# A change to a kernel

A Trainium2 kernel in Tile. Each change is traced through the code before it is run; then its result is given, and at the end why.

## The inputs

From the reference program:

~~~python
D_MODEL = 1024
BATCH = 1
SEQ = 256
DEPTH = 2
CTX_LEN = 256
GRID_W = 64
CONV_DIM = 512
CONV_K = 31
NA_HEADS = 8
HEAD_DIM = 64
NA_DIM = NA_HEADS * HEAD_DIM
NA_KH_MAX = 8
NA_KW = 16
ROPE_THETA = 10000.0
FFN_DIM = 2816
FFN_CONV_K = 3
N_BRANCH = 2
EPS = 1e-6
GLU_END = 2 * CONV_DIM
QKV_END = GLU_END + 3 * NA_DIM
IN_DIM = QKV_END + N_BRANCH * D_MODEL
kernel_name = "hybrid_conformer_natten_dit_trunk"
_drawn_inputs = setup_inputs
def setup_inputs(seed: int = 0) -> dict:
    key = jax.random.key(seed)
    ks = jax.random.split(key, 24)
    n = jax.random.normal
    f32 = jnp.float32
    D = D_MODEL
    return {
        "x": n(ks[0], (BATCH, SEQ, D), f32),
        "c": n(ks[1], (BATCH, D), f32),
        "ctx": n(ks[2], (BATCH, CTX_LEN, D), f32),
        "c_ctx": n(ks[3], (D,), f32),
        "w_ada": n(ks[4], (DEPTH, D, 6 * D), f32) * (0.5 * D ** -0.5),
        "b_ada": n(ks[5], (DEPTH, 6 * D), f32) * 0.02,
        "norm1_g": 1.0 + 0.02 * n(ks[6], (DEPTH, D), f32),
        "w_in": n(ks[7], (DEPTH, D, IN_DIM), f32) * D ** -0.5,
        "conv_dw": n(ks[8], (DEPTH, CONV_K, CONV_DIM), f32) * CONV_K ** -0.5,
        "conv_dw_b": n(ks[9], (DEPTH, CONV_DIM), f32) * 0.02,
        "conv_ln_g": 1.0 + 0.02 * n(ks[10], (DEPTH, CONV_DIM), f32),
        "conv_ln_b": n(ks[11], (DEPTH, CONV_DIM), f32) * 0.02,
        "w_conv_out": n(ks[12], (DEPTH, CONV_DIM, D), f32) * CONV_DIM ** -0.5,
        "na_rpb": n(ks[13], (DEPTH, NA_HEADS, 2 * NA_KH_MAX - 1, 2 * NA_KW - 1), f32) * 0.1,
        "w_na_out": n(ks[14], (DEPTH, NA_DIM, D), f32) * NA_DIM ** -0.5,
        "w_out": n(ks[15], (DEPTH, D, D), f32) * D ** -0.5,
        "norm2_g": 1.0 + 0.02 * n(ks[16], (DEPTH, D), f32),
        "w_up": n(ks[17], (DEPTH, D, 2 * FFN_DIM), f32) * D ** -0.5,
        "ffn_dw": n(ks[18], (DEPTH, FFN_CONV_K, 2 * FFN_DIM), f32) * FFN_CONV_K ** -0.5,
        "ffn_dw_b": n(ks[19], (DEPTH, 2 * FFN_DIM), f32) * 0.02,
        "w_down": n(ks[20], (DEPTH, FFN_DIM, D), f32) * FFN_DIM ** -0.5,
        "final_norm_g": 1.0 + 0.02 * n(ks[21], (D,), f32),
    }
def setup_inputs(seed=0):
    import zlib
    import numpy as np
    out = dict(_drawn_inputs(seed))
    spreads = {}
    factors = {'norm1_g': 8.0,
     'conv_dw_b': 8.0,
     'conv_ln_g': 8.0,
     'conv_ln_b': 8.0,
     'na_rpb': 8.0,
     'norm2_g': 6.84,
     'ffn_dw_b': 7.105,
     'final_norm_g': 2.748}
    for name, (base, spread) in spreads.items():
        noise = np.random.default_rng([zlib.crc32(name.encode()), seed]).standard_normal(out[name].shape)
        drawn = base * np.exp(spread * noise) if base else spread * noise
        out[name] = jnp.asarray(drawn.astype(out[name].dtype))
    for name, factor in factors.items():
        out[name] = (out[name] * factor).astype(out[name].dtype)
    return out
~~~

## The kernel

This version passes the check below.

~~~python
from contextlib import ExitStack
import concourse.bass as bass
import concourse.tile as tile
from concourse import mybir
from concourse._compat import with_exitstack
from concourse.masks import make_identity
F32 = mybir.dt.float32
F32R = mybir.dt.float32r
AF = mybir.ActivationFunctionType
ALU = mybir.AluOpType
AX = mybir.AxisListType
P = 128
D = 1024
KD = D // P
DEPTH = 2
S = 256
GW = 64
HEADS = 8
HD = 64
CONV = 512
KC = CONV // P
TAPS = 31
PAD = TAPS // 2
FFN = 2816
KF = FFN // P
EPS = 1e-6
MASKED = -1.0e30
UW = 1024
LAT, CTX = slice(0, S), slice(S, 2 * S)
N1G, DW, DWB, LNG, LNB, N2G, FDW, FDB, BADA, NPAR = 0, 8, 132, 136, 140, 144, 152, 284, 328, 376
U_GLU0, U_V, U_IN, U_BR, U_WO, U_UP, U_DN = 0, 2, 6, 36, 44, 52, 96
NU = 118
T_GLU, T_Q, T_K, T_GATE = 0, 6, 10, 14
SWAP16 = [(i + 16) % 32 for i in range(32)]
@with_exitstack
def trunk(ctx: ExitStack, tc: tile.TileContext, xt, cvec, wall, wada, params, bias_t, rope_t, out):
    nc = tc.nc
    pe, act, dve, pool, sp = nc.tensor, nc.scalar, nc.vector, nc.gpsimd, nc.sync
    PS = bass.MemoryType.PSUM
    cp = ctx.enter_context(tc.tile_pool(name="const", bufs=1))
    xp = ctx.enter_context(tc.tile_pool(name="x", bufs=1))
    wp = ctx.enter_context(tc.tile_pool(name="w", bufs=1))
    hp = ctx.enter_context(tc.tile_pool(name="h", bufs=1))
    tp = ctx.enter_context(tc.tile_pool(name="tmp", bufs=1))
    psp = ctx.enter_context(tc.tile_pool(name="ps", bufs=1, space=PS))
    uid = [0]
    def nm(s):
        uid[0] += 1
        return f"{s}_{uid[0]}"
    BANKS = {"main": 4, "sc": 2, "pt": 1, "po": 1}
    def psum(tag="main"):
        return psp.tile([P, 512], F32, tag=tag, bufs=BANKS[tag], name=nm(tag))
    def tmp(w=512):
        return tp.tile([P, w], F32, tag="t", bufs=5, name=nm("t"))
    def small(shape, tag, bufs=2):
        return tp.tile(shape, F32, tag=tag, bufs=bufs, name=nm(tag))
    def sl(w, i):
        return w[:, i * P : (i + 1) * P]
    side = []
    def add_side(gen):
        side.append(gen)
    def slot():
        for g in list(side):
            try:
                next(g)
            except StopIteration:
                side.remove(g)
    def whole(g):
        while True:
            try:
                next(g)
            except StopIteration as e:
                return e.value
    def finish(g):
        for _ in g:
            pass
        if g in side:
            side.remove(g)
    cv = cp.tile([P, KD, 2], F32, name="cv")
    sp.dma_start(cv, cvec)
    par = cp.tile([P, DEPTH * NPAR + KD], F32, name="par")
    sp.dma_start(par, params)
    ident = cp.tile([P, P], F32, name="ident")
    make_identity(nc, ident)
    ones = cp.tile([P, P], F32, name="ones")
    dve.memset(ones, 1.0 / CONV)
    mhalf = cp.tile([P, 4], F32, name="mhalf")
    dve.memset(mhalf, -0.5)
    sil = cp.tile([P, KD, 32], F32, name="sil")
    dve.memset(sil, 0.0)
    act.activation(sil[:, :, 0:2], cv, AF.Silu)
    def pr(l, off, n):
        return par[:, l * NPAR + off : l * NPAR + off + n]
    def raw_unit(src):
        r = wp.tile([P, UW], F32, tag="raw", bufs=4, name=nm("raw"))
        sp.dma_start(r, src)
        return r
    lo_turn = [0, (0, 1)]
    def wunit(l, u):
        r = raw_unit(wall[l, u])
        hi = wp.tile([P, UW], F32R, tag="whi", bufs=4, name=nm("whi"))
        lo = wp.tile([P, UW], F32R, tag="wlo", bufs=4, name=nm("wlo"))
        act.copy(hi, r)
        lo_turn[0] += 1
        e = (dve, pool)[lo_turn[1][lo_turn[0] % len(lo_turn[1])]]
        e.tensor_tensor(lo, r, hi.bitcast(F32), ALU.subtract)
        return hi, lo
    def cols(w, i):
        return sl(w[0], i), sl(w[1], i)
    def mm3(ps, w, xh, xl, start, stop):
        pe.matmul(ps, w[0], xh, start=start, stop=False)
        pe.matmul(ps, w[0], xl, start=False, stop=False)
        pe.matmul(ps, w[1], xh, start=False, stop=stop)
    def group(ps, ws, xh, xl, c, half=True):
        n = len(ws)
        for k in range(n):
            mm3(ps[:, c], ws[k], xh[k][:, c], xl[k][:, c], k == 0, k == n - 1)
            if half and k == n // 2 - 1 and c.stop - c.start > S:
                slot()
        if half:
            slot()
        return ps
    def unit8(l, u):
        w = wunit(l, u)
        return [cols(w, i) for i in range(KD)]
    mods = [cp.tile([P, 6 * KD, 2], F32, name=f"mod{l}") for l in range(DEPTH)]
    def ada_products(l, j, bank):
        ps = psum(bank)
        for u in range(2):
            r = raw_unit(wada[l, 2 * j + u])
            for g in range(4):
                pe.matmul(
                    ps[32 * g : 32 * g + 32, :S], sil[:, 4 * u + g, :], r[:, g * S : (g + 1) * S],
                    start=u == 0, stop=u == 1,
                )
        ev = tp.tile([P, S], F32, tag="ev", bufs=2, name=nm("ev"))
        act.copy(ev, ps[:, :S])
        return ev
    def ada_sums(l, j, ev):
        n = slice(j, j + 9, 8) if l == 0 and j < 8 else slice(2 * j, 2 * j + 2)
        pt = psum("pt")
        for i in range(2):
            pe.transpose(sl(pt, i), sl(ev, i), ident)
        m = mods[l][:, n, :]
        dve.tensor_reduce(m, pt[:, :S].rearrange("p (i g s) -> p i s g", i=2, g=4)[:, :, 0:2, :], AX.X, ALU.add)
        b = par[:, l * NPAR + BADA : l * NPAR + BADA + 6 * KD][:, n].unsqueeze(2).to_broadcast([P, 2, 2])
        dve.tensor_tensor(m, m, b, ALU.add)
    def ada_all(chunks):
        late = None
        for l, j in chunks:
            ev = ada_products(l, j, "sc")
            if late:
                ada_sums(*late)
            late = (l, j, ev)
            yield
            yield
        yield
        ada_sums(*late)
    def ada_now(j):
        ev = ada_products(0, j, "po")
        yield
        ada_sums(0, j, ev)
        gain(0, 1, N1G, j)
    def mod2(l, part, k):
        return mods[l][:, part * KD + k, :]
    def mod(l, part, k, s):
        return mod2(l, part, k)[:, s : s + 1]
    gains = {}
    def gain(l, part, off, k):
        if (l, part) not in gains:
            gains[l, part] = cp.tile([P, KD, 2], F32, name=f"gain{l}_{part}")
        a = gains[l, part][:, k, :]
        g = pr(l, off + k, 1).to_broadcast([P, 2])
        dve.scalar_tensor_tensor(a, mod2(l, part, k), 1.0, g, ALU.add, ALU.mult)
    x = [xp.tile([P, 2 * S], F32, name=f"x{k}") for k in range(KD)]
    class SumSq:
        def __init__(self, T, e=pool):
            self.T, self.n, self.e = T, 0, e
            self.acc = tp.tile([P, 512], F32, tag="acc", bufs=2, name=nm("acc"))
        def add(self, src, last=False):
            T = self.T
            if self.n == 0:
                act.activation(self.acc[:, :T], src, AF.Square)
            else:
                q = tmp()
                act.activation(q[:, :T], src, AF.Square)
                e = dve if last else self.e
                e.tensor_tensor(self.acc[:, :T], self.acc[:, :T], q[:, :T], ALU.add)
            self.n += 1
    def rstd(acc, T, n, bank):
        nt = T // P
        pt = psum("pt")
        for t in range(nt):
            pe.transpose(sl(pt, t), sl(acc, t), ident)
        red = small([P, nt], "red")
        dve.tensor_reduce(red, pt[:, :T].rearrange("p (t k) -> p t k", t=nt), AX.X, ALU.add)
        dve.tensor_scalar(red, red, 1.0 / n, EPS, ALU.mult, ALU.add)
        rs = small([P, nt], "rs")
        pool.tensor_tensor(rs, red, mhalf[:, :nt], ALU.pow)
        yield
        rb = tmp()
        dve.tensor_copy(
            rb[:, :T].rearrange("p (t k) -> p t k", t=nt), rs.unsqueeze(2).to_broadcast([P, nt, P])
        )
        pb = psum(bank)
        for t in range(nt):
            pe.transpose(sl(pb, t), sl(rb, t), ident)
        return pb
    def h_tiles():
        return [[hp.tile([P, 512], F32R, tag=f"h{i}{k}", name=nm("h")) for k in range(KD)] for i in range(2)]
    def modulated(l, pb, scale, shift, k, h, streams):
        c = slice(streams[0] * S, (streams[-1] + 1) * S)
        T = c.stop - c.start
        hi, lo = h[0][k], h[1][k]
        y = tmp()
        dve.tensor_tensor(y[:, c], x[k][:, c], pb[:, :T], ALU.mult)
        f = tmp()
        for s in streams:
            cs = slice(s * S, (s + 1) * S)
            a, b = gains[l, scale][:, k, s : s + 1], mod(l, shift, k, s)
            act.activation(hi[:, cs], y[:, cs], AF.Identity, bias=b, scale=a)
            dve.tensor_scalar(f[:, cs], y[:, cs], a, b, ALU.mult, ALU.add)
        e = pool if k % 2 else dve
        e.tensor_tensor(lo[:, c], f[:, c], hi[:, c].bitcast(F32), ALU.subtract)
    def norm(l, acc, T, scale, shift, goff, h, streams):
        pb = yield from rstd(acc, T, D, "po")
        for k in range(KD):
            if streams[0] == 0:
                gain(l, scale, goff, k)
        for k in range(KD):
            modulated(l, pb, scale, shift, k, h, streams)
            if k % 2:
                yield
    class Attention:
        def __init__(self, l, eb, T, V, oh, ol):
            self.l, self.eb, self.T, self.V, self.oh, self.ol = l, eb, T, V, oh, ol
            self.todo, self.soft, self.pv = [], [], []
        def pair(self, j, qs, ks, bt):
            po = []
            lat, cx = [None, None], [None, None]
            for i in range(2):
                for qt in range(2):
                    self.todo.append((j, i, qt, qs, ks, bt, po, lat))
            if self.T > S:
                for i in range(2):
                    self.todo.append((j, i, None, qs, ks, bt, po, cx))
        def busy(self):
            return self.todo or self.soft or self.pv
        def run(self):
            while True:
                self.step()
                yield
        def step(self):
            for e in self.soft + self.pv:
                e[0] += 1
            if self.pv and self.pv[0][0] >= 1:
                self.pv.pop(0)[1]()
            if self.soft and self.soft[0][0] >= 2:
                self.turn(*self.soft.pop(0)[1:])
            if self.todo:
                it = self.todo.pop(0)
                (self.scores if it[2] is not None else self.ctx_scores)(it)
        def scores(self, it):
            j, i, qt, qs, ks, bt, po, pts = it
            c = slice(qt * P, (qt + 1) * P)
            ps = psum("sc")
            pe.matmul(ps, qs[:, i, c], ks[:, 0, i, :], start=True, stop=False)
            pe.matmul(ps, qs[:, i, c], ks[:, 1, i, :], start=False, stop=True)
            dve.tensor_tensor(ps[:, :S], ps[:, :S], bt[:, i, qt, :], ALU.add)
            mx = small([P, 1], "mx")
            dve.tensor_reduce(mx, ps, AX.X, ALU.max, negate=True)
            pp = self.eb.tile([P, 512], F32, tag="pp", bufs=2, name=nm("pp"))
            sm = small([P, 1], "sm")
            act.activation(pp, ps, AF.Exp, bias=mx, accum_out=sm)
            ri = small([P, 1], "ri")
            dve.reciprocal(ri, sm)
            dve.tensor_scalar_mul(pp, pp, ri)
            self.soft.append([0, it, pp])
        def ctx_scores(self, it):
            j, i, qt, qs, ks, bt, po, pts = it
            ps = psum("sc")
            for q in range(2):
                c = slice(S + q * P, S + (q + 1) * P)
                o = ps[:, q * S : (q + 1) * S]
                pe.matmul(o, qs[:, i, c], ks[:, 0, i, CTX], start=True, stop=False)
                pe.matmul(o, qs[:, i, c], ks[:, 1, i, CTX], start=False, stop=True)
            mx = small([P, 2], "mx2")
            dve.tensor_reduce(mx, ps.rearrange("p (q k) -> p q k", q=2), AX.X, ALU.max, negate=True)
            pp = self.eb.tile([P, 512], F32, tag="pp", bufs=2, name=nm("pp"))
            sm = small([P, 2], "sm2")
            for q in range(2):
                c = slice(q * S, (q + 1) * S)
                act.activation(pp[:, c], ps[:, c], AF.Exp, bias=mx[:, q : q + 1], accum_out=sm[:, q : q + 1])
            ri = small([P, 2], "ri2")
            dve.reciprocal(ri, sm)
            for q in range(2):
                c = slice(q * S, (q + 1) * S)
                dve.tensor_scalar_mul(pp[:, c], pp[:, c], ri[:, q : q + 1])
            self.soft.append([0, it, pp])
        def turn(self, it, pp):
            j, i, qt, qs, ks, bt, po, pts = it
            pt = psum("pt")
            if pts[i] is None:
                pts[i] = self.eb.tile([P, 4, S], F32, tag="pT", bufs=2, name=nm("pT"))
            if qt is not None:
                for kt in range(4):
                    pe.transpose(sl(pt, kt), sl(pp, kt), ident)
                act.copy(pts[i][:, :, qt * P : (qt + 1) * P], pt.rearrange("p (k q) -> p k q", k=4))
                if qt == 1 and i == 1:
                    self.pv.append([0, lambda: self.values(j, po, pts, LAT, range(4))])
            else:
                for q in range(2):
                    for kt in range(2):
                        pe.transpose(pt[:, kt * S + q * P : kt * S + (q + 1) * P], sl(pp, 2 * q + kt), ident)
                act.copy(pts[i][:, 0:2, :], pt.rearrange("p (k q) -> p k q", k=2))
                if i == 1:
                    self.pv.append([0, lambda: self.values(j, po, pts, CTX, range(2, 4))])
        def values(self, j, po, pts, c, kts):
            if not po:
                po.append(psum("po"))
            po = po[0]
            for kt in kts:
                for i in range(2):
                    h = 2 * j + i
                    pe.matmul(
                        po[i * HD : (i + 1) * HD, c], self.V[kt][:, h * HD : (h + 1) * HD],
                        pts[i][:, kt - kts[0], :], start=kt == kts[0], stop=kt == kts[-1],
                    )
            if c.stop == self.T:
                c = slice(0, self.T)
                act.copy(self.oh[j][:, c], po[:, c])
                dve.tensor_tensor(self.ol[j][:, c], po[:, c], self.oh[j][:, c].bitcast(F32), ALU.subtract)
    ss0 = SumSq(2 * S, dve)
    for k in range(KD):
        sp.dma_start(x[k], xt[k])
        ss0.add(x[k], k == KD - 1)
    h1 = h_tiles()
    ss = None
    for l in range(DEPTH):
        last = l == DEPTH - 1
        NS = 1 if last else 2
        T = NS * S
        ALL = slice(0, T)
        with ExitStack() as e1a:
            ea = e1a.enter_context(tc.tile_pool(name=f"ea{l}", bufs=1))
            cb = [ea.tile([P, NS, S], F32, name=f"cb{l}_{j}") for j in range(KC)]
            oh = [ea.tile([P, T], F32R, name=f"oh{l}_{j}") for j in range(4)]
            ol = [ea.tile([P, T], F32R, name=f"ol{l}_{j}") for j in range(4)]
            rope = ea.tile([P, 4, S], F32, name=f"rope{l}")
            us = [ea.tile([P, NS, S + 2 * PAD], F32, name=f"u{l}_{i}") for i in range(2)]
            for u in us:
                pool.memset(u, 0.0)
            gates = []
            def new_gate(pool_, n):
                g = pool_.tile([P, T], F32, name=f"g{l}_{n}")
                gates.append(g)
                return g
            taps = []
            def conv_tap(j, t):
                w = par[:, l * NPAR + DW + j * TAPS + t : l * NPAR + DW + j * TAPS + t + 1]
                src = us[j % 2][:, :, t : t + S]
                if t == 0:
                    dve.tensor_scalar(cb[j], src, w, pr(l, DWB + j, 1), ALU.mult, ALU.add)
                else:
                    dve.scalar_tensor_tensor(cb[j], src, w, cb[j], ALU.mult, ALU.add)
            def conv_run(n):
                while True:
                    for _ in range(n):
                        if taps:
                            conv_tap(*taps.pop(0))
                    yield
            def glu(j, pa, pg):
                while taps and taps[0][0] <= j - 2:
                    conv_tap(*taps.pop(0))
                sg = tmp()
                act.activation(sg[:, :T], pg[:, :T], AF.Sigmoid)
                dve.tensor_tensor(
                    us[j % 2][:, :, PAD : PAD + S],
                    pa[:, :T].rearrange("p (s t) -> p s t", s=NS),
                    sg[:, :T].rearrange("p (s t) -> p s t", s=NS), ALU.mult,
                )
                taps.extend((j, t) for t in range(TAPS))
            def in_group(t, c, tag="main"):
                return group(psum(tag), unit8(l, U_IN + t), *h1, c)
            def glu_groups(j):
                pa = in_group(T_GLU + 2 * (j - 1), ALL)
                pg = in_group(T_GLU + 2 * (j - 1) + 1, ALL)
                glu(j, pa, pg)
            def gate(pool_, n):
                ps = in_group(T_GATE + n, ALL)
                act.activation(new_gate(pool_, n), ps[:, :T], AF.Sigmoid)
            with ExitStack() as e1b:
                eb = e1b.enter_context(tc.tile_pool(name=f"eb{l}", bufs=1))
                V = [eb.tile([P, CONV], F32, name=f"V{l}_{t}") for t in range(4)]
                att = Attention(l, eb, T, V, oh, ol)
                def v_tile(pv, w, k, toks):
                    i = k % 2
                    for t in toks:
                        c = slice(t * P, (t + 1) * P)
                        b = slice(i * 512, (i + 1) * 512)
                        pe.matmul(pv[t], h1[0][k][:, c], w[0][:, b], start=k == 0, stop=False)
                        pe.matmul(pv[t], h1[1][k][:, c], w[0][:, b], start=False, stop=False)
                        pe.matmul(pv[t], h1[0][k][:, c], w[1][:, b], start=False, stop=k == KD - 1)
                if l == 0:
                    pg0 = [psum("sc") for _ in range(2)]
                    pv = [psum() for _ in range(4)]
                    nxt = ada_now(0)
                    next(nxt)
                    ps = whole(rstd(ss0.acc, 2 * S, D, "po"))
                    pb = tp.tile([P, 512], F32, tag="acc", bufs=2, name="rstd0")
                    act.copy(pb, ps)
                    finish(nxt)
                    wg = wv = None
                    for k in range(KD):
                        if k % 2 == 0:
                            wv = wunit(l, U_V + k // 2)
                        modulated(0, pb, 1, 0, k, h1, (0, 1))
                        if k + 1 < KD:
                            nxt = ada_now(k + 1)
                            next(nxt)
                        v_tile(pv, wv, k, range(4))
                        if k % 4 == 0:
                            wg = wunit(l, U_GLU0 + k // 4)
                        if k + 1 < KD:
                            finish(nxt)
                        for i in range(2):
                            mm3(pg0[i], cols(wg, 4 * i + k % 4), h1[0][k], h1[1][k], k == 0, k == KD - 1)
                    sp.dma_start(rope, rope_t)
                    glu(0, *pg0)
                else:
                    sp.dma_start(rope, rope_t)
                    pg0 = [psum("sc") for _ in range(2)]
                    for uu in range(2):
                        wg = wunit(l, U_GLU0 + uu)
                        for i in range(2):
                            for kk in range(4):
                                k = 4 * uu + kk
                                mm3(pg0[i][:, ALL], cols(wg, 4 * i + kk), h1[0][k][:, ALL], h1[1][k][:, ALL], k == 0, k == KD - 1)
                            slot()
                    glu(0, *pg0)
                    glu_groups(1)
                lo_turn[1] = (1,)
                conv = conv_run(3)
                add_side(conv)
                def qk(j):
                    bt = eb.tile([P, 2, 2, S], F32, tag="bias", bufs=2, name=nm("bias"))
                    sp.dma_start(bt, bias_t[l, j])
                    for what in range(2):
                        w = T if what == 0 else 2 * S
                        ps = in_group((T_Q, T_K)[what] + j, slice(0, w))
                        r1, r2 = tmp(), tmp()
                        dve.tensor_tensor(r1[:, LAT], ps[:, LAT], rope[:, 2 * what, :], ALU.mult)
                        dve.stream_shuffle(r2[:, LAT], ps[:, LAT], SWAP16)
                        dve.tensor_tensor(r2[:, LAT], r2[:, LAT], rope[:, 2 * what + 1, :], ALU.mult)
                        dve.tensor_tensor(r1[:, LAT], r1[:, LAT], r2[:, LAT], ALU.add)
                        f = eb.tile([P, 2, 512], F32R, tag="qk", name=nm("qk"))
                        act.copy(f[:, 0, LAT], r1[:, LAT])
                        dve.tensor_tensor(f[:, 1, LAT], r1[:, LAT], f[:, 0, LAT].bitcast(F32), ALU.subtract)
                        if w > S:
                            sc = HD ** -0.5 if what == 0 else 1.0
                            act.activation(f[:, 0, CTX], ps[:, CTX], AF.Identity, scale=sc)
                            dve.scalar_tensor_tensor(
                                f[:, 1, CTX], ps[:, CTX], sc, f[:, 0, CTX].bitcast(F32), ALU.mult, ALU.subtract
                            )
                        fb = f.bitcast(F32)
                        a, b = slice(0, HD), slice(HD, P)
                        while att.todo:
                            att.step()
                        if what == 0:
                            qs = eb.tile([P, 2, T], F32R, tag="qs", name=nm("qs"))
                            q = qs.bitcast(F32)
                            sp.dma_start(q[a, 0, :], fb[a, 0, :w])
                            sp.dma_start(q[b, 0, :], fb[a, 1, :w])
                            sp.dma_start(q[a, 1, :], fb[b, 1, :w])
                            sp.dma_start(q[b, 1, :], fb[b, 0, :w])
                        else:
                            ks = eb.tile([P, 2, 2, 2 * S], F32R, tag="ks", name=nm("ks"))
                            kk = ks.bitcast(F32)
                            for d in (a, b):
                                sp.dma_start(kk[d, :, 0, :], fb[a, :, :w])
                                sp.dma_start(kk[d, :, 1, :], fb[b, :, :w])
                    att.pair(j, qs, ks, bt)
                if l == 0:
                    for t in range(4):
                        act.copy(V[t], pv[t])
                    qk(0)
                    arun = att.run()
                    add_side(arun)
                    for j in range(1, 4):
                        glu_groups(j)
                        qk(j)
                else:
                    wvs = [wunit(l, U_V + uu) for uu in range(4)]
                    for half in range(2):
                        pv = {t: psum() for t in (2 * half, 2 * half + 1)}
                        for k in range(KD):
                            v_tile(pv, wvs[k // 2], k, pv)
                            if k % 2:
                                slot()
                        for t, p in pv.items():
                            act.copy(V[t], p)
                    qk(0)
                    arun = att.run()
                    add_side(arun)
                    for j in range(1, 4):
                        if j < 3:
                            glu_groups(j + 1)
                        qk(j)
                n = 0
                while att.busy() and n < 6:
                    gate(ea, n)
                    n += 1
                while att.busy():
                    slot()
                side.remove(arun)
            with ExitStack() as e1c:
                ec = e1c.enter_context(tc.tile_pool(name=f"ec{l}", bufs=1))
                if l == 0:
                    g1 = ada_all([(0, j) for j in range(8, 20)])
                    add_side(g1)
                sh_ = [ec.tile([P, T], F32R, name=f"sh{l}_{j}") for j in range(KC)]
                sl_ = [ec.tile([P, T], F32R, name=f"sl{l}_{j}") for j in range(KC)]
                def layer_norm():
                    flat = [c.rearrange("p s t -> p (s t)") for c in cb]
                    sm = tp.tile([P, 512], F32, tag="acc", bufs=2, name=nm("acc"))
                    while taps and taps[0][0] < KC - 1:
                        yield
                    pool.tensor_tensor(sm[:, :T], flat[0], flat[1], ALU.add)
                    pool.tensor_tensor(sm[:, :T], sm[:, :T], flat[2], ALU.add)
                    while taps:
                        yield
                    dve.tensor_tensor(sm[:, :T], sm[:, :T], flat[3], ALU.add)
                    yield
                    pm = psum("po")
                    pe.matmul(pm[:, :T], ones, sm[:, :T], start=True, stop=True)
                    s2 = SumSq(T)
                    for j in range(KC):
                        dve.tensor_tensor(flat[j], flat[j], pm[:, :T], ALU.subtract)
                        s2.add(flat[j], j == KC - 1)
                    yield
                    yield
                    pb = yield from rstd(s2.acc, T, CONV, "po")
                    for j in range(KC):
                        dve.tensor_tensor(flat[j], flat[j], pb[:, :T], ALU.mult)
                        act.activation(flat[j], flat[j], AF.Silu, bias=pr(l, LNB + j, 1), scale=pr(l, LNG + j, 1))
                        act.copy(sh_[j], flat[j])
                        dve.tensor_tensor(sl_[j], flat[j], sh_[j].bitcast(F32), ALU.subtract)
                        yield
                ln = layer_norm()
                add_side(ln)
                for n in range(n, 2 * KD):
                    lo_turn[1] = (1,) if taps else (0,)
                    gate(ec, n)
                while taps:
                    slot()
                side.remove(conv)
                z = h_tiles()
                ahead = []
                def attention_part(n):
                    w = unit8(l, U_BR + n)
                    ahead.append((w, group(psum(), w[KC:], oh, ol, ALL)))
                for n in range(2):
                    attention_part(n)
                finish(ln)
                for n in range(KD):
                    if n + 2 < KD:
                        attention_part(n + 2)
                    w, pa = ahead[n]
                    pc = group(psum("po"), w[:KC], sh_, sl_, ALL)
                    ta, tb = tmp(), tmp()
                    dve.tensor_tensor(ta[:, :T], pa[:, :T], gates[KD + n], ALU.mult)
                    dve.tensor_tensor(tb[:, :T], pc[:, :T], gates[n], ALU.mult)
                    dve.tensor_tensor(ta[:, :T], ta[:, :T], tb[:, :T], ALU.add)
                    act.copy(z[0][n][:, :T], ta[:, :T])
                    dve.tensor_tensor(z[1][n][:, :T], ta[:, :T], z[0][n][:, :T].bitcast(F32), ALU.subtract)
                if l == 0:
                    finish(g1)
                lo_turn[1] = (0, 1)
                def residual(ss_, ps, part, n, s, off):
                    c = slice(s * S, (s + 1) * S)
                    dve.scalar_tensor_tensor(x[n][:, c], ps[:, off : off + S], mod(l, part, n, s), x[n][:, c], ALU.mult, ALU.add)
                    ss_.add(x[n][:, c], n == KD - 1)
                h2 = z
                sss = []
                for s in range(NS):
                    ss_ = SumSq(S)
                    sss.append(ss_)
                    for n in range(KD):
                        ps = group(psum(), unit8(l, U_WO + n), *z, slice(s * S, (s + 1) * S))
                        residual(ss_, ps, 2, n, s, s * S)
                    if s == 0 and not last:
                        nl = norm(l, ss_.acc, S, 4, 3, N2G, h2, (0,))
                        add_side(nl)
        with ExitStack() as e2:
            ef = e2.enter_context(tc.tile_pool(name=f"ef{l}", bufs=1))
            if not last:
                finish(nl)
                nl = norm(l, sss[1].acc, S, 4, 3, N2G, h2, (1,))
                add_side(nl)
            else:
                nl = norm(l, sss[0].acc, S, 4, 3, N2G, h2, (0,))
                finish(nl)
            def ffn_conv(ps, t):
                c = tmp()[:, :T].rearrange("p (s t) -> p s t", s=NS)
                pv_ = ps[:, :T].rearrange("p (s t) -> p s t", s=NS)
                w = [pr(l, FDW + 3 * t + i, 1) for i in range(3)]
                act.activation(c, pv_, AF.Identity, bias=pr(l, FDB + t, 1), scale=w[1])
                dve.scalar_tensor_tensor(
                    c[:, :, 1:], pv_[:, :, : S - 1], w[0], c[:, :, 1:], ALU.mult, ALU.add
                )
                dve.scalar_tensor_tensor(
                    c[:, :, : S - 1], pv_[:, :, 1:], w[2], c[:, :, : S - 1], ALU.mult, ALU.add
                )
                return c
            fh, fl = [], []
            def ffn_out(i, pa, pg):
                cg = ffn_conv(pg, KF + i)
                act.activation(cg, cg, AF.Silu)
                ca = ffn_conv(pa, i)
                cg_, ca_ = (c.rearrange("p s t -> p (s t)") for c in (cg, ca))
                dve.tensor_tensor(ca_, ca_, cg_, ALU.mult)
                a = ef.tile([P, T], F32R, name=f"fh{l}_{i}")
                b = ef.tile([P, T], F32R, name=f"fl{l}_{i}")
                act.copy(a, ca_)
                pool.tensor_tensor(b, ca_, a.bitcast(F32), ALU.subtract)
                fh.append(a)
                fl.append(b)
            ups = [U_UP + t for i in range(KF) for t in (i, KF + i)]
            first = [unit8(l, u) for u in ups[:4]]
            pss = [psum("sc"), psum("sc"), psum(), psum()]
            if last:
                for k in range(KD):
                    for w, ps in zip(first, pss):
                        mm3(ps[:, ALL], w[k], h2[0][k][:, ALL], h2[1][k][:, ALL], k == 0, k == KD - 1)
            else:
                for s in range(NS):
                    for w, ps in zip(first, pss):
                        group(ps, w, *h2, slice(s * S, (s + 1) * S))
                        slot()
                    finish(nl)
                add_side(ada_all([(0, j) for j in range(20, 24)] + [(1, j) for j in range(24)]))
            ffn_out(0, pss[0], pss[1])
            ffn_out(1, pss[2], pss[3])
            for i in range(2, KF):
                pa = group(psum(), unit8(l, ups[2 * i]), *h2, ALL)
                pg = group(psum(), unit8(l, ups[2 * i + 1]), *h2, ALL)
                ffn_out(i, pa, pg)
            for g in list(side):
                finish(g)
            if not last:
                h1 = h_tiles()
            for s in range(NS):
                ss = SumSq(S)
                wu = None
                c = slice(s * S, (s + 1) * S)
                for n in range(KD):
                    ps = psum()
                    for k in range(KF):
                        t = n * KF + k
                        if t % 8 == 0:
                            wu = wunit(l, U_DN + t // 8)
                        mm3(ps[:, :S], cols(wu, t % 8), fh[k][:, c], fl[k][:, c], k == 0, k == KF - 1)
                        if k % 8 == 7:
                            slot()
                    residual(ss, ps, 5, n, s, 0)
                if not last:
                    nl = norm(1, ss.acc, S, 1, 0, N1G, h1, (s,))
                    add_side(nl)
                    if s == 1:
                        pass
    pb = whole(rstd(ss.acc, S, D, "po"))
    for k in range(0, KD, 2):
        y = tmp()
        for i in range(2):
            g = par[:, DEPTH * NPAR + k + i : DEPTH * NPAR + k + i + 1]
            dve.scalar_tensor_tensor(y[:, i * S : (i + 1) * S], x[k + i][:, :S], g, pb[:, :S], ALU.mult, ALU.mult)
        sp.dma_start(out[k // 2], y)
def _tiles(w):
    import numpy as np
    k, n = w.shape
    return np.ascontiguousarray(w.reshape(k // P, P, n // P, P).transpose(2, 1, 0, 3)).reshape(n // P, P, k)
def _units(w_in, w_conv_out, w_na_out, w_out, w_up, w_down):
    import numpy as np
    t_in = _tiles(w_in)
    glu0 = [np.concatenate([t_in[0][:, h], t_in[4][:, h]], axis=1) for h in (slice(0, 512), slice(512, 1024))]
    v = w_in[:, 2048:2560].reshape(4, 2, P, 512).transpose(0, 2, 1, 3).reshape(4, P, UW)
    glu = [t_in[i] for j in range(1, 4) for i in (j, 4 + j)]
    branch = np.concatenate([_tiles(w_conv_out), _tiles(w_na_out)], axis=2)
    down = _tiles(w_down).reshape(8, P, KF, P).transpose(0, 2, 1, 3).reshape(22, 8, P, P)
    down = down.transpose(0, 2, 1, 3).reshape(22, P, UW)
    return np.stack([*glu0, *v, *glu, *t_in[8:16], *t_in[20:36], *branch, *_tiles(w_out), *_tiles(w_up), *down])
def _ada_units(w):
    import numpy as np
    u = w.reshape(DEPTH, 2, 4, P, 24, S).transpose(0, 4, 1, 3, 2, 5).reshape(DEPTH, 48, P, UW).copy()
    u[0, :16] = w[0][:, : 2 * D].reshape(2, 4, P, 2, 8, P).transpose(4, 0, 2, 1, 3, 5).reshape(16, P, UW)
    return u
def _rope_tables():
    import numpy as np
    half = HD // 2
    inv = (np.float32(10000.0) ** (-np.arange(0, half, 2, dtype=np.float32) / np.float32(half))).astype(np.float32)
    t = np.arange(S)
    pos = np.stack([(t // GW), (t % GW)]).astype(np.float32)
    d = np.arange(P) % HD
    ang = pos[d // half] * inv[d % 16][:, None]
    cos, sin = np.cos(ang.astype(np.float64)), np.sin(ang.astype(np.float64))
    sin = np.where((d % half < 16)[:, None], -sin, sin)
    sc = HD ** -0.5
    return np.stack([cos * sc, sin * sc, cos, sin], axis=1).astype(np.float32)
def _bias_layout(rpb):
    import numpy as np
    c = np.arange(GW)
    start = np.clip(c - 8, 0, GW - 16)
    kc = np.arange(GW)
    inside = (kc[None] >= start[:, None]) & (kc[None] < start[:, None] + 16)
    at = np.where(inside, kc[None] - c[:, None] + 15, 0)
    t = rpb[:, :, 4:11][:, :, :, at]
    t = np.where(inside, t, np.float32(MASKED))
    t = t.transpose(0, 3, 1, 2, 4).reshape(DEPTH, GW, HEADS, 7 * GW)
    rows = [t[:, :, :, (3 - r) * GW : (7 - r) * GW] for r in range(4)]
    b = np.stack(rows, axis=1).reshape(DEPTH, 2, P, 4, 2, S)
    return np.ascontiguousarray(b.transpose(0, 3, 2, 4, 1, 5))
def kernel(**inputs):
    import numpy as np
    import concourse.bacc as bacc
    from concourse.bass_utils import run_bass_kernel_spmd
    a = {k: np.asarray(v) for k, v in inputs.items()}
    f32 = np.float32
    def chan(v):
        return v.reshape(-1, P).T
    xs = np.concatenate([a["x"][0], a["ctx"][0]], axis=0)
    par = []
    for l in range(DEPTH):
        par += [
            chan(a["norm1_g"][l]),
            a["conv_dw"][l].reshape(TAPS, KC, P).transpose(2, 1, 0).reshape(P, -1),
            chan(a["conv_dw_b"][l]), chan(a["conv_ln_g"][l]), chan(a["conv_ln_b"][l]), chan(a["norm2_g"][l]),
            a["ffn_dw"][l].reshape(3, 2 * KF, P).transpose(2, 1, 0).reshape(P, -1),
            chan(a["ffn_dw_b"][l]), chan(a["b_ada"][l]),
        ]
    par.append(chan(a["final_norm_g"]))
    arrays = {
        "xt": np.ascontiguousarray(xs.T.reshape(KD, P, 2 * S)),
        "cvec": np.ascontiguousarray(np.stack([a["c"][0].reshape(KD, P).T, a["c_ctx"].reshape(KD, P).T], axis=2)),
        "wall": np.stack([
            _units(*(a[n][l] for n in ("w_in", "w_conv_out", "w_na_out", "w_out", "w_up", "w_down")))
            for l in range(DEPTH)
        ]),
        "wada": _ada_units(a["w_ada"]),
        "params": np.ascontiguousarray(np.concatenate(par, axis=1)),
        "bias_t": _bias_layout(a["na_rpb"]),
        "rope_t": _rope_tables(),
    }
    nc = bacc.Bacc("TRN2", target_bir_lowering=False, num_devices=1)
    args = [
        nc.dram_tensor(f"in_{n}", v.shape, mybir.dt.from_np(v.dtype), kind="ExternalInput").ap()
        for n, v in arrays.items()
    ]
    out = nc.dram_tensor("out_0", (KD // 2, P, 2 * S), F32, kind="ExternalOutput").ap()
    with tile.TileContext(nc) as tc:
        trunk(tc, *args, out)
    r = run_bass_kernel_spmd(nc, [{f"in_{n}": v for n, v in arrays.items()}], core_ids=[0])
    got = r.results[0]["out_0"]
    return np.ascontiguousarray(got.reshape(KD // 2, P, 2, S).transpose(0, 2, 1, 3).reshape(D, S).T).reshape(1, S, D).astype(f32, copy=False)
~~~

## The check

Each version is built for the chip and then run in the instruction-level simulator with its race detector on. The run must end, and the outputs must be finite and agree with the reference within bounds. A version can fail by a data race, a semaphore race, a deadlock, NaN or inf, wrong values, a read of memory that it has not written, or a refusal by the build. The simulator fills memory that was never written with NaN and refuses most reads of bytes that still belong to an earlier tile. Tile gives a tile its slot at its first write; tiles of one tag take their slots in the order in which the code first writes them, while other ready work may be reordered; a deadlock over slots is found when the kernel is built.

## Change 1, to the kernel above

~~~diff
--- before.py
+++ after.py
@@ -96,10 +96,10 @@
         sp.dma_start(r, src)
         return r
     lo_turn = [0, (0, 1)]
-    def wunit(l, u):
+    def wunit(l, u, at=None):
         r = raw_unit(wall[l, u])
-        hi = wp.tile([P, UW], F32R, tag="whi", bufs=4, name=nm("whi"))
-        lo = wp.tile([P, UW], F32R, tag="wlo", bufs=4, name=nm("wlo"))
+        hi = (at or wp).tile([P, UW], F32R, tag="whi", bufs=4, name=nm("whi"))
+        lo = (at or wp).tile([P, UW], F32R, tag="wlo", bufs=4, name=nm("wlo"))
         act.copy(hi, r)
         lo_turn[0] += 1
         e = (dve, pool)[lo_turn[1][lo_turn[0] % len(lo_turn[1])]]
@@ -120,8 +120,8 @@
         if half:
             slot()
         return ps
-    def unit8(l, u):
-        w = wunit(l, u)
+    def unit8(l, u, at=None):
+        w = wunit(l, u, at)
         return [cols(w, i) for i in range(KD)]
     mods = [cp.tile([P, 6 * KD, 2], F32, name=f"mod{l}") for l in range(DEPTH)]
     def ada_products(l, j, bank):
@@ -156,6 +156,28 @@
             yield
         yield
         ada_sums(*late)
+    def ada_vector(l, chunks, streams):
+        for j in chunks:
+            accs = [tp.tile([P, 512], F32, tag="acc", bufs=2, name=nm("acc")) for s in streams]
+            for u in range(4):
+                r = raw_unit(wada[l, 4 * j + u])
+                for i in range(2):
+                    k = 2 * u + i
+                    w = r[:, i * 512 : (i + 1) * 512]
+                    for s, acc in zip(streams, accs):
+                        c = sil[:, k, s : s + 1]
+                        if k == 0:
+                            dve.tensor_scalar_mul(acc, w, c)
+                        else:
+                            dve.scalar_tensor_tensor(acc, w, c, acc, ALU.mult, ALU.add)
+                yield
+            for s, acc in zip(streams, accs):
+                pt = psum("pt")
+                for i in range(4):
+                    pe.transpose(sl(pt, i), sl(acc, i), ident)
+                m = mods[l][:, 4 * j : 4 * j + 4, s]
+                dve.tensor_reduce(m, pt.rearrange("p (i k) -> p i k", i=4), AX.X, ALU.add)
+                dve.tensor_tensor(m, m, pr(l, BADA + 4 * j, 4), ALU.add)
     def ada_now(j):
         ev = ada_products(0, j, "po")
         yield
@@ -177,30 +199,37 @@
         def __init__(self, T, e=pool):
             self.T, self.n, self.e = T, 0, e
             self.acc = tp.tile([P, 512], F32, tag="acc", bufs=2, name=nm("acc"))
+            self.parts = [self.acc]
         def add(self, src, last=False):
             T = self.T
             if self.n == 0:
                 act.activation(self.acc[:, :T], src, AF.Square)
+            elif last and T == S:
+                q = self.acc[:, S:]
+                dve.tensor_tensor(q, src, src, ALU.mult)
+                self.parts.append(q)
             else:
                 q = tmp()
                 act.activation(q[:, :T], src, AF.Square)
                 e = dve if last else self.e
                 e.tensor_tensor(self.acc[:, :T], self.acc[:, :T], q[:, :T], ALU.add)
             self.n += 1
-    def rstd(acc, T, n, bank):
-        nt = T // P
+    def rstd(ss, n, bank):
+        nt, np_ = ss.T // P, len(ss.parts)
         pt = psum("pt")
-        for t in range(nt):
-            pe.transpose(sl(pt, t), sl(acc, t), ident)
+        for i, p in enumerate(ss.parts):
+            for t in range(nt):
+                pe.transpose(sl(pt, t * np_ + i), sl(p, t), ident)
         red = small([P, nt], "red")
-        dve.tensor_reduce(red, pt[:, :T].rearrange("p (t k) -> p t k", t=nt), AX.X, ALU.add)
+        dve.tensor_reduce(red, pt[:, : ss.T * np_].rearrange("p (t k) -> p t k", t=nt), AX.X, ALU.add)
         dve.tensor_scalar(red, red, 1.0 / n, EPS, ALU.mult, ALU.add)
         rs = small([P, nt], "rs")
         pool.tensor_tensor(rs, red, mhalf[:, :nt], ALU.pow)
         yield
+        yield
         rb = tmp()
         dve.tensor_copy(
-            rb[:, :T].rearrange("p (t k) -> p t k", t=nt), rs.unsqueeze(2).to_broadcast([P, nt, P])
+            rb[:, : ss.T].rearrange("p (t k) -> p t k", t=nt), rs.unsqueeze(2).to_broadcast([P, nt, P])
         )
         pb = psum(bank)
         for t in range(nt):
@@ -218,19 +247,21 @@
         for s in streams:
             cs = slice(s * S, (s + 1) * S)
             a, b = gains[l, scale][:, k, s : s + 1], mod(l, shift, k, s)
-            act.activation(hi[:, cs], y[:, cs], AF.Identity, bias=b, scale=a)
-            dve.tensor_scalar(f[:, cs], y[:, cs], a, b, ALU.mult, ALU.add)
+            i1 = act.activation(hi[:, cs], y[:, cs], AF.Identity, bias=b, scale=a)
+            i2 = dve.tensor_scalar(f[:, cs], y[:, cs], a, b, ALU.mult, ALU.add)
         e = pool if k % 2 else dve
         e.tensor_tensor(lo[:, c], f[:, c], hi[:, c].bitcast(F32), ALU.subtract)
-    def norm(l, acc, T, scale, shift, goff, h, streams):
-        pb = yield from rstd(acc, T, D, "po")
+        return i1, i2
+    def norm(l, acc, scale, shift, goff, h, streams):
+        pb = yield from rstd(acc, D, "po")
         for k in range(KD):
             if streams[0] == 0:
                 gain(l, scale, goff, k)
         for k in range(KD):
-            modulated(l, pb, scale, shift, k, h, streams)
+            done = modulated(l, pb, scale, shift, k, h, streams)
             if k % 2:
                 yield
+        return done
     class Attention:
         def __init__(self, l, eb, T, V, oh, ol):
             self.l, self.eb, self.T, self.V, self.oh, self.ol = l, eb, T, V, oh, ol
@@ -406,7 +437,7 @@
                     pv = [psum() for _ in range(4)]
                     nxt = ada_now(0)
                     next(nxt)
-                    ps = whole(rstd(ss0.acc, 2 * S, D, "po"))
+                    ps = whole(rstd(ss0, D, "po"))
                     pb = tp.tile([P, 512], F32, tag="acc", bufs=2, name="rstd0")
                     act.copy(pb, ps)
                     finish(nxt)
@@ -539,7 +570,7 @@
                         s2.add(flat[j], j == KC - 1)
                     yield
                     yield
-                    pb = yield from rstd(s2.acc, T, CONV, "po")
+                    pb = yield from rstd(s2, CONV, "po")
                     for j in range(KC):
                         dve.tensor_tensor(flat[j], flat[j], pb[:, :T], ALU.mult)
                         act.activation(flat[j], flat[j], AF.Silu, bias=pr(l, LNB + j, 1), scale=pr(l, LNG + j, 1))
@@ -583,23 +614,23 @@
                 h2 = z
                 sss = []
                 for s in range(NS):
-                    ss_ = SumSq(S)
+                    ss_ = SumSq(S, dve if last else pool)
                     sss.append(ss_)
                     for n in range(KD):
                         ps = group(psum(), unit8(l, U_WO + n), *z, slice(s * S, (s + 1) * S))
                         residual(ss_, ps, 2, n, s, s * S)
                     if s == 0 and not last:
-                        nl = norm(l, ss_.acc, S, 4, 3, N2G, h2, (0,))
+                        nl = norm(l, ss_, 4, 3, N2G, h2, (0,))
                         add_side(nl)
         with ExitStack() as e2:
             ef = e2.enter_context(tc.tile_pool(name=f"ef{l}", bufs=1))
             if not last:
                 finish(nl)
-                nl = norm(l, sss[1].acc, S, 4, 3, N2G, h2, (1,))
+                nl = norm(l, sss[1], 4, 3, N2G, h2, (1,))
                 add_side(nl)
             else:
-                nl = norm(l, sss[0].acc, S, 4, 3, N2G, h2, (0,))
-                finish(nl)
+                nl = norm(l, sss[0], 4, 3, N2G, h2, (0,))
+                done = whole(nl)
             def ffn_conv(ps, t):
                 c = tmp()[:, :T].rearrange("p (s t) -> p s t", s=NS)
                 pv_ = ps[:, :T].rearrange("p (s t) -> p s t", s=NS)
@@ -622,11 +653,13 @@
                 a = ef.tile([P, T], F32R, name=f"fh{l}_{i}")
                 b = ef.tile([P, T], F32R, name=f"fl{l}_{i}")
                 act.copy(a, ca_)
-                pool.tensor_tensor(b, ca_, a.bitcast(F32), ALU.subtract)
+                (dve if i >= KF - 2 else pool).tensor_tensor(b, ca_, a.bitcast(F32), ALU.subtract)
                 fh.append(a)
                 fl.append(b)
             ups = [U_UP + t for i in range(KF) for t in (i, KF + i)]
-            first = [unit8(l, u) for u in ups[:4]]
+            lo_turn[1] = (1,) if last else (0, 1)
+            first = [unit8(l, u, ef if last else None) for u in ups[:4]]
+            lo_turn[1] = (0, 1)
             pss = [psum("sc"), psum("sc"), psum(), psum()]
             if last:
                 for k in range(KD):
@@ -638,19 +671,26 @@
                         group(ps, w, *h2, slice(s * S, (s + 1) * S))
                         slot()
                     finish(nl)
-                add_side(ada_all([(0, j) for j in range(20, 24)] + [(1, j) for j in range(24)]))
+                def ada_rest():
+                    yield from ada_all([(0, j) for j in range(20, 24)] + [(1, j) for j in range(8)])
+                    yield from ada_vector(1, range(4, 12), (0,))
+                add_side(ada_rest())
             ffn_out(0, pss[0], pss[1])
             ffn_out(1, pss[2], pss[3])
             for i in range(2, KF):
-                pa = group(psum(), unit8(l, ups[2 * i]), *h2, ALL)
-                pg = group(psum(), unit8(l, ups[2 * i + 1]), *h2, ALL)
+                with ExitStack() as after:
+                    if last and i < 4:
+                        for d in done:
+                            after.enter_context(tc.issue_after(d.ins))
+                    w = [unit8(l, ups[2 * i + t]) for t in range(2)]
+                pa, pg = (group(psum(), w_, *h2, ALL) for w_ in w)
                 ffn_out(i, pa, pg)
             for g in list(side):
                 finish(g)
             if not last:
                 h1 = h_tiles()
             for s in range(NS):
-                ss = SumSq(S)
+                ss = SumSq(S, dve if last else pool)
                 wu = None
                 c = slice(s * S, (s + 1) * S)
                 for n in range(KD):
@@ -664,11 +704,11 @@
                             slot()
                     residual(ss, ps, 5, n, s, 0)
                 if not last:
-                    nl = norm(1, ss.acc, S, 1, 0, N1G, h1, (s,))
+                    nl = norm(1, ss, 1, 0, N1G, h1, (s,))
                     add_side(nl)
                     if s == 1:
                         pass
-    pb = whole(rstd(ss.acc, S, D, "po"))
+    pb = whole(rstd(ss, D, "po"))
     for k in range(0, KD, 2):
         y = tmp()
         for i in range(2):
@@ -693,6 +733,7 @@
     import numpy as np
     u = w.reshape(DEPTH, 2, 4, P, 24, S).transpose(0, 4, 1, 3, 2, 5).reshape(DEPTH, 48, P, UW).copy()
     u[0, :16] = w[0][:, : 2 * D].reshape(2, 4, P, 2, 8, P).transpose(4, 0, 2, 1, 3, 5).reshape(16, P, UW)
+    u[1, 16:] = w[1][:, 2 * D :].reshape(4, 2, P, 8, 512).transpose(3, 0, 2, 1, 4).reshape(32, P, UW)
     return u
 def _rope_tables():
     import numpy as np
~~~

### Trace

1. The diff by hunk.
 - `wunit`/`unit8`: an `at` pool for tags `whi`/`wlo` (4 bufs each, [128,1024], 4 KiB per partition).
 - `ada_vector`: new; uses tags `acc` and `raw`, bank `pt`, and `mods[l][:, 4j:4j+4, s]`.
 - `SumSq`: a `parts` list; for T == 256 the last square goes to `acc[:, 256:]`.
 - `rstd`: takes the object; `pt` columns are ordered `t * np_ + i`; one more `yield`.
 - `modulated`/`norm`: return two instructions.
 - Callers of `rstd`/`norm`: new arguments; the adder of the two `SumSq(S, ...)` sums becomes `dve` in the last layer.
 - FFN: `ef` holds the first four weight pairs when `last`; `lo_turn` is altered; `b` goes to DVE for i >= 20.
 - `ada_rest`: replaces the layer-1 chunks 0..23 by `ada_all` 0..7 plus `ada_vector(1, range(4, 12), (0,))`.
 - FFN loop: both weight units of a pair come before the groups; `issue_after` for i = 2, 3.
 - `_ada_units`: relays out `u[1, 16:]`.

2. Pool `at` and space. `first = [unit8(l, u, ef if last else None) ...]` adds 4 × 4 KiB for `whi` and the same for `wlo` to `ef1`: 32 KiB. In layer 1 T = 256, so `fh`/`fl` are 44 tiles of 1 KiB, 44 KiB. The total is 76 KiB. In layer 0 the same phase holds 44 tiles of 2 KiB, 88 KiB, in the passing code. The growth stays under that peak.

3. Slots of the doubled weight fetch. With i = 2, `w` takes two of the four `whi`/`wlo` slots, and the groups that release them follow. With i = 3 the other two are taken; with i = 4 the first two are released by the groups of i = 2, already traced. The raw slots are released by `act.copy(hi, r)` and the subtraction. No cycle is formed.

4. `issue_after(d.ins)`: could the edge point forward? `done = whole(nl)` returns `i1` (ScalarE) and `i2` (VectorE) of k = 7, both traced before the loop. They need `x`, `pb` and the gains, none of which comes from the units for i = 2 or 3. The added copies merely queue behind them. The four `first` units lie outside the block.

5. `SumSq` with parts. T = 256, n = 0 writes `acc[:, :256]`; n = 1..6 add into it; n = 7 has `last and T == S`, so `q = self.acc[:, S:]` is written by `dve.tensor_tensor(q, src, src, ALU.mult)`. In `rstd`, nt = 2 and np_ = 2: t = 0 puts part 0 at columns 0..127 and part 1 at 128..255; t = 1 fills 256..511. The reduce reads `pt[:, :512]` as [128, 2, 256], all of it transposed into. `ss0` has T = 512, one part, 512 columns. The layer norm of layer 1 (T = 256) takes the last square at j = 3. All sums are complete, and every column read is written.

6. The second `yield` in `rstd`. `whole` and `finish` drain any number of yields; in the side list the generator just takes one more slot. `pb` is still claimed after it. `return done` passes through `whole`, which returns `e.value`.

7. Layout of `ada_vector`. `u[1,16:]` has rows split (u, i, p) with k = 2u + i and columns (j', n), j' = j − 4. Unit `4 * j + u` for j = 4, u = 0 is index 16, the first rewritten one; j = 11, u = 3 is index 47, the last. `r[:, i*512:(i+1)*512]` is row block k, columns 2048 + 512j' + n, which is channel tile 4j onwards. `acc` sums w·sil over k in each partition; the four transposes and the reduce over X sum over partitions. `m` then gets the bias of `pr(l, BADA + 4 * j, 4)`. The values of stream 0 are right. `(1, j)` for j in 0..7 uses units 0..15, which keep the old layout, and fills tiles 0..15 for both streams.

8. `acc` slots in `ada_vector`: one tile per chunk, two bufs. `ada_rest` joins the side list after `finish(nl)`, so both norm accumulators of layer 0 have had their last reads traced; the down-projection's `SumSq` starts after `for g in list(side): finish(g)`. `pt` is claimed, filled and reduced inside one step. The VectorE multiply reads SBUF fp32 with a [P,1] scalar, which is legal.

9. Question: with `streams = (0,)`, is column 1 of tiles 16..47 of `mods[1]` read anywhere? Writers of `mods[1]`: `ada_sums` for tiles 0..15, both streams; `ada_vector` for tiles 16..47 at `[:, 4*j : 4*j+4, s]` with s = 0 alone. `mods = [cp.tile([P, 6 * KD, 2], ...)]` is followed by no memset.
 Readers in layer 1: `residual` uses `mod(l, 2, n, 0)` and `mod(l, 5, n, 0)`, column 0, written. `modulated` uses `mod(l, 3, k, 0)`, written. `norm(1, ss, 1, 0, N1G, ...)` calls `gain(1, 1, ...)` on tiles 8..15, both columns written.

10. The remaining reader is `nl = norm(l, sss[0], 4, 3, N2G, h2, (0,))`. Since `streams[0] == 0` it calls `gain(1, 4, N2G, k)` for k = 0..7. There `dve.scalar_tensor_tensor(a, mod2(l, part, k), 1.0, g, ...)` takes `mod2` = `mods[1][:, 32 + k, :]`, a [128, 2] operand, with `a` also [128, 2] and `g` broadcast to [P, 2]. Column 1 of tile 32 has no writer: before the change `ada_all` chunk (1, 16) wrote tiles 32 and 33 for both streams through `[:, :, 0:2, :]`; that chunk is gone. The diff leaves `gain` whole-width. So the k = 0 call reads 128 never-written elements, and so do k = 1..7.
 The `const` tile lives for the whole kernel, so no other tile supplies those bytes; they hold the fill NaN.

11. Does it spread? `gains[1, 4][:, k, 1]` becomes NaN, but `modulated` for streams `(0,)` takes `[:, k, s : s + 1]` with s = 0. The final output would be finite; the fault is the read itself.

12. Remaining place: `(dve if i >= KF - 2 else pool)` only swaps an engine on SBUF fp32 operands; both may do it.

13. Weighing. Space, slots, layouts and the parted sums all close. The one fault is met on every schedule: layer 1's second-norm gain reads stream 1 of modulation tiles 32..39, which nothing writes any longer. It should appear in simulation as a read of never-written memory; a report of the NaN it yields on the way is the lesser possibility.

Verdict before the run: it reads memory that it has not written, or goes out of bounds (chance of passing: 6 in 100).

### Result

The version read memory that it had not written, or went out of bounds.

~~~text
RuntimeError: Attempt to read data for sbuf tensor mod1_90 (id: 13) accessed memory that's partially uninitialized
~~~

## Trying a fix

Step 10 of the trace names the fault. The message's `mod1_90` is the tile `mods[1]`, named `f"mod{l}"`, and "partially uninitialized" fits its two-column operand in `gain(1, 4, N2G, k)`: column 0 written, column 1 not. The read must shrink to the written stream; nothing in layer 1 uses the other result.

~~~diff
--- before.py
+++ after.py
@@ -192,7 +192,8 @@
         if (l, part) not in gains:
             gains[l, part] = cp.tile([P, KD, 2], F32, name=f"gain{l}_{part}")
-        a = gains[l, part][:, k, :]
-        g = pr(l, off + k, 1).to_broadcast([P, 2])
-        dve.scalar_tensor_tensor(a, mod2(l, part, k), 1.0, g, ALU.add, ALU.mult)
+        n = 1 if l == DEPTH - 1 and part == 4 else 2
+        a = gains[l, part][:, k, :n]
+        g = pr(l, off + k, 1).to_broadcast([P, n])
+        dve.scalar_tensor_tensor(a, mod2(l, part, k)[:, :n], 1.0, g, ALU.add, ALU.mult)
     x = [xp.tile([P, 2 * S], F32, name=f"x{k}") for k in range(KD)]
     class SumSq:
~~~

`gain(1, 4, N2G, k)` now reads and writes one column, which `ada_vector` fills and `modulated` for streams `(0,)` reads. The gains of layer 0 and `gain(1, 1, ...)` keep both columns, all written by `ada_sums`. No tile, slot or bank is added. What remains is a broadcast of one column to width one, which should be legal, and a fault in the later part of layer 1 that the early stop hid, such as in the `issue_after` blocks or the parted sums. Chance of passing: 88 in 100.

The patched version passed the check.

The run confirms that the patched version, not run on a chip, builds and agrees with the reference, and that nothing else in change 1 fails the check. Narrowing `gain(1, 4, N2G, k)` cures the fault: the unwritten column is no longer read. It adds no order and gives up no part of the change, since column 1 of `gains[1, 4]` had no reader. The read did not have to shrink, as the try says: by the check's rule, writing column 1 of tiles 32..39 before `gain` reads it would also do. No single hunk was tested alone.

## Why change 1 failed

The rule comes from the check: a version can fail by a read of memory that it has not written; for the VectorE operand here the read is refused whether or not its result is used. The passing kernel was protected because its `ada_all` ran all 24 chunks of layer 1, and `ada_sums` wrote both streams of each tile, so a whole-width `gain` was always covered.

On a chip, only `gains[1, 4][:, k, 1]` would take stale bytes. `modulated` reads column `s` = 0 there, so by the code the output would be unharmed; not run on a chip.

The trace in hindsight. Steps 9 and 10 decided it: step 9 matched the writers of `mods[1]` to its readers, and step 10 found the unwritten column behind the whole-width `gain`. Both hold in a recount. By the code, step 11 also holds that the output would be finite; the failing run stopped before it could show this. The space, slots, layouts and parted sums that the trace cleared, in steps 2, 3, 5 and 7, raised no fault in the patched version, which passed with them unchanged.

To carry over. When a change stops computing one column or stream of a shared buffer, list every remaining reader of that buffer with its full access shape, including helpers that read both columns although their result is used for one.
